# A change to a kernel

A Trainium2 kernel in raw Bass. Each change is traced through the code before it is run; then its result is given, and at the end why.

## The inputs

From the reference program:

~~~python
D_MODEL = 2048
BATCH = 1
SEQ = 256
DEPTH = 1
GDN_HEADS = 8
GDN_DK = 128
GDN_DV = 128
ML_HEADS = 4
ML_DQK = 128
ML_DV = 256
GDN_QK_W = GDN_HEADS * GDN_DK
GDN_V_W = GDN_HEADS * GDN_DV
ML_QK_W = ML_HEADS * ML_DQK
ML_V_W = ML_HEADS * ML_DV
D_MIX = GDN_V_W + ML_V_W
D_FF = 5632
CONV_WIDTH = 4
CHUNK = 64
NORM_EPS = 1e-6
GATE_SOFTCAP = 15.0
PART_SIZES = (GDN_QK_W, GDN_QK_W, GDN_V_W, GDN_V_W, GDN_HEADS, GDN_HEADS,
              ML_QK_W, ML_QK_W, ML_V_W, ML_V_W, ML_HEADS, ML_HEADS)
D_IN_PROJ = sum(PART_SIZES)
SPLIT_IDX = tuple(int(s) for s in np.cumsum(PART_SIZES)[:-1])
kernel_name = 'hybrid_gdn_mlstm_macaron_layer'
_drawn_inputs = setup_inputs
def setup_inputs(seed: int = 0) -> dict:
    key = jax.random.key(seed)
    ks = jax.random.split(key, 24)
    f32 = jnp.float32
    def normal(k, shape, scale):
        return jax.random.normal(k, shape, f32) * scale
    def gain(k, shape):
        return 1.0 + 0.02 * jax.random.normal(k, shape, f32)
    x = normal(ks[0], (BATCH, SEQ, D_MODEL), 1.0)
    ffn1_norm_w = gain(ks[1], (DEPTH, D_MODEL))
    ffn1_w_gate = normal(ks[2], (DEPTH, D_MODEL, D_FF), D_MODEL ** -0.5)
    ffn1_w_up = normal(ks[3], (DEPTH, D_MODEL, D_FF), D_MODEL ** -0.5)
    ffn1_w_down = normal(ks[4], (DEPTH, D_FF, D_MODEL), D_FF ** -0.5)
    mix_norm_w = gain(ks[5], (DEPTH, D_MODEL))
    w_in = normal(ks[6], (DEPTH, D_MODEL, D_IN_PROJ), D_MODEL ** -0.5)
    conv_w = normal(ks[7], (DEPTH, CONV_WIDTH, 2 * GDN_QK_W + GDN_V_W), CONV_WIDTH ** -0.5)
    gdn_a_log = jnp.log(jax.random.uniform(ks[8], (DEPTH, GDN_HEADS), f32, 1.0, 16.0))
    dt = jnp.exp(jax.random.uniform(ks[9], (DEPTH, GDN_HEADS), f32, math.log(1e-3), math.log(1e-1)))
    gdn_dt_bias = dt + jnp.log(-jnp.expm1(-dt))
    gdn_norm_w = gain(ks[10], (DEPTH, GDN_DV))
    ml_i_bias = normal(ks[11], (DEPTH, ML_HEADS), 0.1)
    ml_f_bias = jnp.linspace(3.0, 6.0, ML_HEADS, dtype=f32)[None, :] + normal(ks[12], (DEPTH, ML_HEADS), 0.1)
    w_out = normal(ks[13], (DEPTH, D_MIX, D_MODEL), D_MIX ** -0.5)
    ffn2_norm_w = gain(ks[14], (DEPTH, D_MODEL))
    ffn2_w_gate = normal(ks[15], (DEPTH, D_MODEL, D_FF), D_MODEL ** -0.5)
    ffn2_w_up = normal(ks[16], (DEPTH, D_MODEL, D_FF), D_MODEL ** -0.5)
    ffn2_w_down = normal(ks[17], (DEPTH, D_FF, D_MODEL), D_FF ** -0.5)
    final_norm_w = gain(ks[18], (D_MODEL,))
    return {'x': x, 'ffn1_norm_w': ffn1_norm_w, 'ffn1_w_gate': ffn1_w_gate, 'ffn1_w_up': ffn1_w_up,
            'ffn1_w_down': ffn1_w_down, 'mix_norm_w': mix_norm_w, 'w_in': w_in, 'conv_w': conv_w,
            'gdn_a_log': gdn_a_log, 'gdn_dt_bias': gdn_dt_bias, 'gdn_norm_w': gdn_norm_w,
            'ml_i_bias': ml_i_bias, 'ml_f_bias': ml_f_bias, 'w_out': w_out, 'ffn2_norm_w': ffn2_norm_w,
            'ffn2_w_gate': ffn2_w_gate, 'ffn2_w_up': ffn2_w_up, 'ffn2_w_down': ffn2_w_down,
            'final_norm_w': final_norm_w}
def setup_inputs(seed=0):
    import zlib
    import numpy as np
    out = dict(_drawn_inputs(seed))
    spreads = {}
    factors = {'gdn_norm_w': 8.0, 'ml_i_bias': 4.165, 'ffn2_norm_w': 8.0, 'final_norm_w': 2.838}
    for name, (base, spread) in spreads.items():
        noise = np.random.default_rng([zlib.crc32(name.encode()), seed]).standard_normal(out[name].shape)
        drawn = base * np.exp(spread * noise) if base else spread * noise
        out[name] = jnp.asarray(drawn.astype(out[name].dtype))
    for name, factor in factors.items():
        out[name] = (out[name] * factor).astype(out[name].dtype)
    return out
~~~

## The kernel

This version passes the check below. Parts that the changes do not touch are left out, as marked.

~~~python
from contextlib import ExitStack
import numpy as np
import concourse.bass as bass
from concourse import mybir
F32 = mybir.dt.float32
F32R = mybir.dt.float32r
ACTF = mybir.ActivationFunctionType
ALU = mybir.AluOpType
P = 128
T = 256
D = 2048
DT_ = D // P
F = 5632
UK = 4
UN = 256
BLK_A, BLK_B = 12, 10
NJD = D // UN
HG, HM = 8, 4
NQKV = 3 * HG
NREST = HG + 2 * HM + 2 * 2 * HM
NG = 2 * HG + 2 * HM
CW = 4
C = 128
NCH = T // C
# ... lines 25 to 36 left out
S_CONV = S_NORM + 4 * DT_
S_GNW = S_CONV + NQKV * CW
S_BIAS = S_GNW + 1
S_ALOG = S_BIAS + NG
S_N = S_ALOG + HG
K_ID, K_TRI, K_LOW, K_LEV = 0, P, 2 * P, 3 * P
K_N = K_LEV + len(LEVELS) * P
# ... lines 44 to 49 left out
def build(nc, stream, x, wg, small, consts, out):
    with ExitStack() as ctx:
        base = (nc.sbuf_base + 63) // 64 * 64
        cursor = [base]
        def sb(name, shape, dt, at=None):
            size = int(np.prod(shape[1:])) * 4
            size = (size + 31) // 32 * 32
            if at is None:
                at = cursor[0]
                cursor[0] += size
                assert cursor[0] <= nc.sbuf_usable_end, name
            return nc.alloc_sbuf_tensor_at(name, shape, dt, offset=at), at + size
        def sem(name):
            return ctx.enter_context(nc.semaphore(name))
# ... lines 64 to 69 stand in the diff
        hs, hs_end = sb("h_split", [P, 2 * BLK_A, 2 * T], F32R)
        qkv, _ = sb("qkv", [P, NQKV, T], F32)
        kc, _ = sb("constants", [P, K_N], F32)
        sm, _ = sb("small", [P, S_N], F32)
        rstd, _ = sb("rstd", [P, T], F32)
        ssq, _ = sb("sum_sq", [P, 2, T], F32)
# ... lines 76 to 81 stand in the diff
        sg, at = sb("gate_silu", [P, 2, T], F32)
# ... lines 83 to 90 stand in the diff
        Y, at = sb("inv_y", [P, NCH, 4, C], F32, at=at)
        Z, at = sb("inv_z", [P, NCH, 4, C], F32, at=at)
        L, at = sb("inv_l", [P, NCH, 4, C], F32, at=at)
        assert at <= hs_end
        wgf, _ = sb("wgate", [P, DT_, NG], F32, at=at - 4 * NCH * C * 4)
        raw, at = sb("conv_in", [P, 2, CW - 1 + T], F32, at=tail)
        cv, at = sb("conv_half", [P, 2, T], F32, at=at)
        cth, at = sb("conv_tanh", [P, 2, T], F32, at=at)
        M, at = sb("coupling", [P, NCH, 4, C], F32, at=both)
        DTr, at = sb("decay_t", [P, NCH, 4, C], F32, at=at)
        rhs_at = at
        R, at = sb("rhs_v", [P, NCH, 4, C], F32, at=at)
        V1, at = sb("v_tok1", [P, 4, C], F32, at=at)
        KD, at = sb("k_dec", [P, 4, C], F32, at=at)
        ER, at = sb("exp_gc_row1", [P, 4, C], F32, at=at)
        gcrow, at = sb("gc_rows", [HG, T], F32, at=at)
        mrow, at = sb("m_rows", [HM, 2, T], F32, at=at)
        gt, at = sb("gates_tok", [P, NCH, NG], F32, at=at)
        th, at = sb("tanh", [P, NCH, 2 * HM], F32, at=at)
        beta, at = sb("beta", [P, NCH, HG], F32, at=at)
        ipre, at = sb("i_pre", [P, NCH, HM], F32, at=at)
        spi, at = sb("softplus_in", [P, NCH, HG + HM], F32, at=at)
        spa, at = sb("softplus_abs", [P, NCH, HG + HM], F32, at=at)
        gl, at = sb("g_and_neg_logf", [P, NCH, HG + HM], F32, at=at)
        rate, at = sb("decay_rate", [P, HG], F32, at=at)
        cum, at = sb("cum_cols", [P, NCH, HG + HM], F32, at=at)
        egn, at = sb("neg_exp_gc", [P, NCH, HG], F32, at=at)
        acol, at = sb("a_cols", [P, NCH, HM], F32, at=at)
        dcol, at = sb("decay_to_end", [P, 4], F32, at=at)
        cursor[0] = max(ffn_end, at)
        glo, at = sb("gates_low", [NG, T], F32, at=both)
        g24, at = sb("gates_rows", [NG, T], F32, at=at)
        srow, at = sb("s_rows", [HM, T], F32, at=rhs_at)
        arow, at = sb("a_rows", [HM, T], F32, at=at)
        wgh, _ = sb("wgate_hi", [P, DT_, NG], F32R)
        wgl, _ = sb("wgate_lo", [P, DT_, NG], F32R)
        pg = ctx.enter_context(nc.psum_tensor("gemm_banks", [P, 2, 2, 512], F32))
        pp = ctx.enter_context(nc.psum_tensor("side_banks", [P, 4, 512], F32))
        ident = kc[:, K_ID:K_ID + P]
        tri, low = kc[:, K_TRI:K_TRI + P], kc[:, K_LOW:K_LOW + P]
# ... lines 131 to 134 left out
        def over(ap, n):
            return ap.rearrange("p (a m) -> p a m", a=1).to_broadcast([ap.shape[0], n, ap.shape[1]])
# ... lines 137 to 150 left out
        h_split = sem("h_split_ready")
        res_done = sem("residual_updated")
        sq_done = sem("squares_ready")
# ... lines 154 to 164 stand in the diff
        wg_split = sem("wgate_split")
        tap0 = sem("conv_tap0")
        conv_step = sem("conv_step")
        conv_tanh = sem("conv_tanh")
        qkv_done = sem("qkv_done")
        out_done = [sem(f"out_landed_{b}") for b in range(2)]
        def w_cols(n, tile):
            return sm[:, bass.ds(tile + (S_NORM + n * DT_), 1)]
        plan, normed0, u, j, m = {}, {}, 0, 0, 0
        for name, jobs, per, n_units, rounds in [
            ("ffn1_up_a", 2 * BLK_A, 2, DT_ // UK, BLK_A), ("ffn1_down_a", NJD, 2, U_DOWN_A, NJD // 2),
            ("ffn1_up_b", 2 * BLK_B, 2, DT_ // UK, BLK_B), ("ffn1_down_b", NJD, 4, U_DOWN_B, NJD // 4),
            ("in_qkv", NQKV // 2, 2, DT_ // UK, NQKV // 4), ("in_rest", NREST // 2, 2, DT_ // UK, NREST // 4),
            ("out", NJD, 2, DT_ // UK, NJD // 2),
            ("ffn2_up_a", 2 * BLK_A, 2, DT_ // UK, BLK_A), ("ffn2_down_a", NJD, 2, U_DOWN_A, NJD // 2),
            ("ffn2_up_b", 2 * BLK_B, 2, DT_ // UK, BLK_B), ("ffn2_down_b", NJD, 4, U_DOWN_B, NJD // 4),
        ]:
            assert per * rounds == jobs and per * n_units % SLOTS == 0 and u % SLOTS == 0 and j % 2 == 0
# ... lines 183 to 200 left out
        gates_mm, gates_lo, gates_sum, gates_t = sem("gates_mm"), sem("gates_low"), sem("gates_sum"), sem("gates_turned")
        gt_ready, gt_act, sp_in, sp_ln = sem("gates_biased"), sem("gates_tanh_exp"), sem("softplus_in"), sem("softplus_ln")
# ... lines 203 to 209 stand in the diff
        y_done, x_done = sem("y_updated"), sem("x_updated")
        l_ready, z_mm, z_done = sem("l_masked"), sem("z_mm"), sem("z_copied")
        yz_mm, xz_mm = sem("yz_mm"), sem("xz_mm")
        vn_mm, vn_done = sem("v_new_mm"), sem("v_new_copied")
# ... lines 214 to 221 stand in the diff
        num_mm, mh_done = sem("m_num_mm"), sem("m_h_done")
        mo_tanh, my_pre, my_hi = sem("mo_tanh"), sem("m_gated"), sem("m_y_hi")
# ... lines 224 to 226 left out
        pairs = HG // 2
        q_at, k_at, v_at = 0, HG, 2 * HG
# ... lines 229 to 232 left out
        def slot(buf, n):
            return half(buf, n).rearrange("p (a t) -> p a t", a=2)
        def tiles(buf):
            return buf[:].rearrange("p n h c -> p (n h) c")
# ... lines 237 to 240 left out
        def bank(b, h):
            return pp[:, b, h * C:(h + 1) * C]
        def gz_gate(p):
            at = (q_at if p < 2 else k_at) + p % 2 * 2
            return qkv[:, at:at + 2, :]
        sums = [(buf, n) for buf in (X, Y, Z, L) for n in range(2)]
# ... lines 247 to 333 left out
        def group_pe(pe, grp):
            h0 = 4 * grp
# ... lines 336 to 431 left out
        def mixer_act(act):
# ... lines 433 to 440 left out
            for g in range(HG):
                if g == 2:
# ... lines 443 to 447 left out
                    act.activation(spa[:], spa[:], ACTF.Exp).then_inc(act_step, 1)
                    act.wait_ge(act_step, 1)
                    act.activation(spa[:], spa[:], ACTF.Ln, bias=1.0).then_inc(sp_ln, 1)
                act.wait_ge(l2_mm, g + 1)
                act.activation(half(*sums[g]), pp[:, 2 + g % 2, :], ACTF.Ln, bias=eps[:]).then_inc(l2_ln, 1)
# ... lines 453 to 455 left out
            for b in range(4):
                act.activation(tiles(sums[2 * b][0]), tiles(sums[2 * b][0]), ACTF.Exp, scale=-0.5).then_inc(l2_std, 1)
            act.wait_ge(gc_ready, 1)
            act.activation(egn[:], cum[:, :, 0:HG], ACTF.Exp).then_inc(eg_done, 1)
# ... lines 460 to 464 left out
            for p in range(pairs):
                act.activation(slot(*sums[p]), qkv[:, v_at + 2 * p:v_at + 2 * p + 2, :], ACTF.Square).then_inc(on_sq, 1)
            for p in range(pairs):
                act.wait_ge(on_mm, p + 1)
                act.activation(half(*sums[p]), pp[:, 2 + p % 2, :], ACTF.Ln, bias=eps[:], scale=1.0 / P).then_inc(on_ln, 1)
                if p % 2:
                    yield
            act.wait_ge(on_ln, pairs)
            for b in range(2):
                act.activation(tiles(sums[2 * b][0]), tiles(sums[2 * b][0]), ACTF.Exp, scale=-0.5).then_inc(on_std, 1)
            for m in range(HM):
                act.wait_ge(me_pre, m + 1)
                act.activation(mE[m % 2], mE[m % 2], ACTF.Exp, scale=-1.0).then_inc(me_exp, 1)
                act.activation(mX[:, m % 2], pp[:, 0, T:2 * T], ACTF.Exp).then_inc(mx_exp, 1)
                act.wait_ge(mv_mm, m + 1)
                act.activation(mV[m % 2], pp[:, 2, :].rearrange("p (a c) -> p a c", a=4), ACTF.Copy).then_inc(mvt_done, 1)
                yield
# ... lines 482 to 488 stand in the diff
                mo = rest[:, mo_at + 2 * m:mo_at + 2 * m + 2, :]
                act.activation(mo, mo, ACTF.Tanh, scale=0.5).then_inc(mo_tanh, 1)
# ... lines 491 to 493 left out
                act.activation(hs[:, HG + 2 * m:HG + 2 * m + 2, 0:T], mY[m % 2], ACTF.Copy).then_inc(my_hi, 1)
                if m:
                    yield
        def group_act(act, grp):
            act.wait_ge(rb_mm, grp + 1)
            for b in range(2):
                ins = act.activation(ER[:, 2 * b:2 * b + 2], pp[:, b, :].rearrange("p (h t) -> p h t", h=2)[:, :, C:T], ACTF.Exp)
# ... lines 501 to 512 stand in the diff
            for c in range(NCH):
                ins = act.activation(half(Y, c), pp[:, c, :], ACTF.Copy)
            ins.then_inc(y1_done, 1)
            yield
            for n in range(NL):
                act.wait_ge(z_mm, grp * NL + n + 1)
                for c in range(NCH):
                    ins = act.activation(half(Z, c), pp[:, 2 + c, :], ACTF.Copy)
                ins.then_inc(z_done, 1)
# ... lines 522 to 524 left out
            act.activation(half(Z, 0), pp[:, 2, :], ACTF.Copy).then_inc(vn_done, 1)
# ... lines 526 to 528 left out
            act.wait_ge(vn_mm, 2 * grp + 2)
            act.activation(half(Z, 1), pp[:, 1, :], ACTF.Copy).then_inc(vn_done, 1)
            yield
# ... lines 532 to 543 stand in the diff
                done[0] += 1
                ins.then_inc(dve_step, 1)
                dve.wait_ge(dve_step, done[0])
            dve.wait_ge(gates_lo, 1)
            step(dve.tensor_tensor(g24[:], pp[0:NG, 0, 0:T], glo[:], ALU.add))
            dve.tensor_tensor(g24[:], g24[:], rstd[0:NG, :], ALU.mult).then_inc(gates_sum, 1)
            yield
            dve.wait_ge(gates_t, 1)
            dve.tensor_tensor(gt[:], pp[:, 1, 0:64].rearrange("p (c n) -> p c n", c=2)[:, :, 0:NG],
                              over(sm[:, S_BIAS:S_BIAS + NG], NCH), ALU.add).then_inc(gt_ready, 1)
            yield
            dve.wait_ge(gt_act, 1)
            dve.tensor_scalar(ipre[:], th[:, :, 0:HM], CAP, None, ALU.mult)
            dve.wait_ge(gt_ready, 1)
            dve.tensor_copy(spi[:, :, 0:HG], gt[:, :, 0:HG])
            step(dve.tensor_scalar(spi[:, :, HG:HG + HM], th[:, :, HM:2 * HM], -CAP, None, ALU.mult))
            dve.scalar_tensor_tensor(spa[:], spi[:], -1.0, spi[:], ALU.mult, ALU.min).then_inc(sp_in, 1)
# ... lines 561 to 565 left out
            dve.scalar_tensor_tensor(gl[:, :, 0:HG], gl[:, :, 0:HG], -1.0, over(rate[:], NCH),
                                     ALU.mult, ALU.mult).then_inc(gl_ready, 1)
# ... lines 568 to 575 left out
            dve.tensor_tensor(mrow[:, 1, :], srow[:], mrow[:, 0, :], ALU.subtract).then_inc(rows_ready, 1)
            for g in range(HG):
# ... lines 578 to 580 left out
                scale = float(P) ** -0.5 if g < HG // 2 else 1.0
                dve.scalar_tensor_tensor(qkv[:, 2 * g:2 * g + 2, :], qkv[:, 2 * g:2 * g + 2, :], scale, slot(*sums[g]),
                                         ALU.mult, ALU.mult).then_inc(l2_done, 1)
            dve.wait_ge(gc_ready, 1)
            dve.tensor_tensor(acol[:], ipre[:], cum[:, :, HG:HG + HM], ALU.add)
            dve.wait_ge(eg_done, 1)
            step(dve.scalar_tensor_tensor(egn[:], egn[:], -1.0, beta[:], ALU.mult, ALU.mult))
            yield
            for grp in range(2):
                yield from group_dve(dve, grp, step)
            yield
            yield
            for m in range(HM):
                dve.wait_ge(mb_mm, m + 1)
                e = mE[m % 2]
# ... lines 596 to 606 stand in the diff
                dve.wait_ge(mqk_mm, m + 1)
                dve.scalar_tensor_tensor(mP[m % 2], pp[:, 1, 0:3 * C], float(P) ** -0.5, e, ALU.mult, ALU.mult).then_inc(p_done, 1)
                yield
                dve.wait_ge(on_pre, m + 1)
# ... lines 611 to 613 left out
                step(dve.tensor_tensor(dn, pp[:, 1, 0:T], mX[:, m % 2], ALU.max))
                step(dve.scalar_tensor_tensor(dn, pp[:, 1, 0:T], -1.0, dn, ALU.mult, ALU.max))
                step(dve.reciprocal(dn, dn))
                dve.scalar_tensor_tensor(qkv[:, 2 * m:2 * m + 2, :], pp[:, 3, :].rearrange("p (e t) -> p e t", e=2), 0.5,
# ... lines 618 to 625 stand in the diff
                dve.wait_ge(mh_done, m + 1)
                if m >= 2:
                    dve.wait_ge(y_split, pairs + m - 1)
                dve.scalar_tensor_tensor(mY[m % 2], rest[:, mo_at + 2 * m:mo_at + 2 * m + 2, :], 1.0,
                                         qkv[:, 2 * m:2 * m + 2, :], ALU.add, ALU.mult).then_inc(my_pre, 1)
                dve.wait_ge(my_hi, m + 1)
                y = slice(HG + 2 * m, HG + 2 * m + 2)
                dve.tensor_tensor(hs[:, y, T:2 * T], mY[m % 2], hs[:, y, 0:T].bitcast(F32), ALU.subtract).then_inc(y_split, 1)
                if m:
                    yield
        def group_dve(dve, grp, step):
            h0 = 4 * grp
            dve.wait_ge(er_done, grp + 1)
# ... lines 639 to 652 stand in the diff
                ins = dve.tensor_tensor(half(DTr, c), pp[:, 2 + c, :], half(DTr, c), ALU.mult)
# ... lines 654 to 659 stand in the diff
                                                   ALU.mult, ALU.mult)
            ins.then_inc(m_done, 1)
            dve.wait_ge(m_done, grp + 1)
            step(dve.tensor_tensor(tiles(L), tiles(M), over(level(0), 8), ALU.mult))
            dve.tensor_tensor(tiles(X), over(ident, 8), tiles(L), ALU.subtract).then_inc(x1_ready, 1)
            yield
            dve.wait_ge(kt_mm, grp + 1)
# ... lines 667 to 677 stand in the diff
                if grp and n < 4:
                    dve.wait_ge(gz_tanh, 1)
                    dve.scalar_tensor_tensor(gz_gate(n), gz_gate(n), 1.0, rest[:, gz_at + 2 * n:gz_at + 2 * n + 2, :],
                                             ALU.add, ALU.mult).then_inc(gz_done, 1)
# ... lines 682 to 685 left out
                for c in range(NCH):
                    y = every_second(half(Y, c), n, 1)
                    ins = dve.tensor_tensor(y, y, every_second(pp[:, c, :], n, 1), ALU.subtract)
                ins.then_inc(y_done, 1)
                if n < NL - 1:
                    dve.wait_ge(xz_mm, grp * (NL - 1) + n + 1)
                    for c in range(NCH):
                        x_even = every_second(half(X, c), n, 0)
                        ins = dve.tensor_tensor(x_even, x_even, every_second(pp[:, 2 + c, :], n, 0), ALU.subtract)
                    ins.then_inc(x_done, 1)
                yield
            dve.wait_ge(z_mm, (grp + 1) * NL)
            dve.tensor_tensor(L[:, 1], qkv[:, q_at + h0:q_at + h0 + 4, C:T], ER[:], ALU.mult).then_inc(qd_done, 1)
# ... lines 699 to 703 left out
            for h in range(4):
                ins = dve.scalar_tensor_tensor(R[:, 1, h], bank(0, h), egn[:, 1, h0 + h:h0 + h + 1], V1[:, h],
                                               ALU.mult, ALU.add)
            ins.then_inc(r1_done, 1)
# ... lines 708 to 714 left out
        def copy_out(dve, h0, c):
            o = qkv[:, v_at + h0:v_at + h0 + 4, c * C:(c + 1) * C]
# ... lines 717 to 719 left out
        def _(sp):
            x_dram = x.rearrange("(k p) t -> p k t", p=P)
            sp.dma_start(sm[:], small).then_inc(small_in, 16)
            for s in range(STAGES):
                sp.dma_start(res[:, 4 * s:4 * s + 4, :], x_dram[:, 4 * s:4 * s + 4, :]).then_inc(x_in[s], 16)
# ... lines 725 to 728 left out
                    sp.dma_start(st[:, s].rearrange("p k n -> p (k n)"),
                                 stream[bass.ds(i * STAGES + s, 1)].rearrange("u p n -> (u p) n")).then_inc(staged[s], 16)
# ... lines 731 to 737 stand in the diff
        def _(pool):
            pool.wait_ge(unit_done, SLOTS + 4)
# ... lines 740 to 744 left out
        def _(pe):
            def job(i, name, jj, rhs, before_unit, side):
                u0, j0, per, n_units, _ = plan[name]
                pe.wait_ge(bank_free, i * per + (j0 + jj + 1))
                for u in range(n_units):
                    g = jj * n_units + u
                    s = g % SLOTS
                    pe.wait_ge(split, i * (per * n_units) + (STAGES + u0 + g + 1))
                    before_unit(jj, u)
                    for n in range(2):
                        for k in range(UK):
                            kt, last = u * UK + k, u == n_units - 1 and k == UK - 1
                            cols = slice(n * P, (n + 1) * P)
# ... lines 758 to 763 left out
            def phase(name, rhs, before_unit, side=iter(()), norm=None):
                for i in rounds_of(pe, name):
                    for jj in range(plan[name][2]):
                        job(i, name, jj, rhs, before_unit, side)
                        if norm is not None and isinstance(i, int) and i == jj == 0:
                            total_squares(norm)
# ... lines 770 to 786 left out
            def ffn(n, norm, block0):
                phase(f"ffn{n}_up_a", xs, after_norm(norm), norm=norm)
                phase(f"ffn{n}_down_a", hs, after_blocks(block0))
                phase(f"ffn{n}_up_b", xs, after_norm(norm))
                phase(f"ffn{n}_down_b", hs, after_blocks(block0 + BLK_A))
# ... lines 792 to 795 left out
            side = mixer_pe(pe)
# ... lines 797 to 803 left out
        def _(act):
            def split_unit(i, per_round, g):
# ... lines 806 to 810 left out
                act.activation(whi[:, s], st[:, s], ACTF.Copy).then_inc(hi_ready, 1)
            def phase(name, scale, finish, side=iter(()), beside_norm=None):
                u0, j0, per, n_units, rounds = plan[name]
                late = 1 if name == "in_rest" else 2
                for i in rounds_of(act, name):
                    for jj in range(per):
                        first = u0 + jj * n_units + SLOTS
                        for u in range(n_units - late):
                            split_unit(i, per * n_units, first + u)
                            next(side, None)
                        act.wait_ge(unit_done, i * (per * n_units) + (SLOTS + u0 + (jj + 1) * n_units))
                        act.activation(tmp[:, jj % 2], pg[:, jj % 2, :, T:2 * T], ACTF.Copy, scale=scale).then_inc(lo_copied, 1)
                        if beside_norm and isinstance(i, int) and i == jj == 0:
                            beside_norm()
                        for u in range(n_units - late, n_units):
                            split_unit(i, per * n_units, first + u)
                            next(side, None)
                        if finish:
                            finish(i, jj)
            def block_finish(name, block0):
                def finish(i, jj):
                    if jj == 0:
                        act.wait_ge(normed, i * 2 + (normed0[name] + 1))
                        act.activation(sg[:], gsum[:], ACTF.Tanh, scale=0.5).then_inc(gate_tanh, 1)
                    else:
                        act.wait_ge(h_ready, i + (block0 + 1))
                        act.activation(hs[:, bass.ds(i * 2, 2), 0:T], hp[:], ACTF.Copy).then_inc(h_hi, 1)
                return finish
            def residual_finish(name, r0, q0, n):
                per = plan[name][2]
                def finish(i, jj):
                    act.wait_ge(res_done, i * per + (r0 + jj + 1))
                    if n < 3:
                        for e in range(2):
# ... lines 845 to 850 stand in the diff
                act.activation(xs[:, t, 0:T], res[:, t, :], ACTF.Copy,
                               scale=w_cols(n, tile)).then_inc(x_hi, 1)
            def norm(n):
                act.wait_ge(ssq_mm, n + 1)
# ... lines 855 to 877 stand in the diff
                for n in range(2):
                    tap = sm[:, bass.ds(i * (4 * CW) + (S_CONV + (2 * jj + n) * CW + CW - 1), 1)]
                    ins = act.activation(cv[:, n], raw[:, n, CW - 1:CW - 1 + T], ACTF.Copy, scale=tap)
                ins.then_inc(tap0, 1)
                act.wait_ge(conv_step, i * (2 * (CW - 1)) + (jj + 1) * (CW - 1))
                act.activation(cth[:], cv[:], ACTF.Tanh).then_inc(conv_tanh, 1)
            def norm_and_gate_weights():
                norm(1)
                act.wait_ge(wg_in, 16)
                act.activation(wgh[:], wgf[:], ACTF.Copy).then_inc(wg_hi, 1)
            phase("in_qkv", 1.0, qkv_finish, beside_norm=norm_and_gate_weights)
            side = mixer_act(act)
            phase("in_rest", 1.0, None, side)
            for _ in side:
                pass
            phase("out", 1.0, residual_finish("out", 2 * NJD, NJD, 2))
            ffn(2, BLK_A + BLK_B, 3 * NJD, 2 * NJD, 2, 3)
            norm(3)
        @block.vector
        def _(dve):
            def split_unit(i, per_round, g):
# ... lines 899 to 902 left out
                dve.tensor_tensor(wlo[:, s], st[:, s], whi[:, s].bitcast(F32), ALU.subtract).then_inc(split, 1)
            def evacuate(i, jj, name, add):
                j0, per = plan[name][1:3]
                dve.wait_ge(lo_copied, i * per + (j0 + jj + 1))
                ins, total = add(i, jj, pg[:, jj % 2, :, 0:T], tmp[:, jj % 2])
                ins.then_inc(bank_free, 1)
# ... lines 909 to 913 left out
            def phase(name, add, finish, side=iter(()), beside_norm=None):
                u0, j0, per, n_units, rounds = plan[name]
                late = 1 if name == "in_rest" else 2
                for i in rounds_of(dve, name):
                    for jj in range(per):
                        first = u0 + jj * n_units + SLOTS
                        for u in range(n_units - late):
                            split_unit(i, per * n_units, first + u)
                            next(side, None)
                        evacuate(i, jj, name, add)
                        if beside_norm and isinstance(i, int) and i == jj == 0:
                            beside_norm()
                        for u in range(n_units - late, n_units):
                            split_unit(i, per * n_units, first + u)
                            next(side, None)
                        if finish:
                            finish(i, jj)
            def add_gate_or_up(i, jj, hi, lo):
                total = (gsum if jj == 0 else usum)[:]
                return dve.tensor_tensor(total, hi, lo, ALU.add), total
            def block_finish(name, block0):
                def finish(i, jj):
                    if jj == 0:
                        dve.wait_ge(gate_tanh, i + (block0 + 1))
                        dve.scalar_tensor_tensor(sg[:], sg[:], 1.0, gsum[:], ALU.add, ALU.mult).then_inc(gate_act, 1)
                    else:
                        dve.wait_ge(gate_act, i + (block0 + 1))
                        dve.wait_ge(h_split, i + (block0 + 1))
                        dve.wait_ge(normed, i * 2 + (normed0[name] + 2))
                        dve.scalar_tensor_tensor(hp[:], sg[:], 0.5, usum[:], ALU.mult, ALU.mult).then_inc(h_ready, 1)
                        dve.wait_ge(h_hi, i + (block0 + 1))
                        t = bass.ds(i * 2, 2)
                        dve.tensor_tensor(hs[:, t, T:2 * T], hp[:], hs[:, t, 0:T].bitcast(F32),
                                          ALU.subtract).then_inc(h_split, 1)
                return finish
            def add_scaled(scale):
                return lambda i, jj, hi, lo: (dve.scalar_tensor_tensor(gsum[:], hi, scale, lo, ALU.mult, ALU.add), gsum[:])
            def clear_squares(n):
                dve.memset(ssq[:], 0.0).then_inc(ssq_part, 1)
                dve.wait_ge(ssq_part, n * (NJD + 1) + 1)
            def residual_finish(name, r0, q0, n):
                j0, per = plan[name][1:3]
                def finish(i, jj):
                    dve.wait_ge(bank_free, i * per + (2 + j0 + jj + 1))
                    t = bass.ds(i * 2 * per + 2 * jj, 2)
                    dve.tensor_tensor(res[:, t, :], res[:, t, :], gsum[:], ALU.add).then_inc(res_done, 1)
                    dve.wait_ge(res_done, i * per + (r0 + jj + 1))
                    if n is not None:
                        if n < 3:
                            for e in range(2):
                                dve.wait_ge(x_hi, i * (2 * per) + (n * DT_ + 2 * jj + e + 1))
                                ins = remainder(n, i * (2 * per) + (2 * jj + e))
                            ins.then_inc(x_ready, 1)
                        dve.wait_ge(sq_done, i * per + (q0 + jj + 1))
                        dve.tensor_tensor(ssq[:], ssq[:], sq[:], ALU.add).then_inc(ssq_part, 1)
                        dve.wait_ge(ssq_part, i * per + (n * (NJD + 1) + 1 + jj + 1))
                return finish
            def remainder(n, tile):
# ... lines 972 to 979 stand in the diff
                phase(f"ffn{n}_down_b", add_scaled(0.5),
                      residual_finish(f"ffn{n}_down_b", jobs0 + NJD, squares0, norm_after))
            dve.memset(ones_t[:], 1.0).then_inc(fills, 1)
            dve.memset(eps[:], EPS).then_inc(fills, 1)
# ... lines 984 to 987 left out
            for q in range(4):
                for e in range(4):
                    dve.wait_ge(x_hi, 4 * q + e + 1)
                    ins = remainder(0, 4 * q + e)
# ... lines 992 to 1004 stand in the diff
            dve.wait_ge(fills, 5)
            def add_qkv(i, jj, hi, lo):
                total = raw[:, :, CW - 1:CW - 1 + T]
                return dve.tensor_tensor(total, hi, lo, ALU.add), total
            def qkv_finish(i, jj):
                job = i * 2 + (jj + 1)
                dve.wait_ge(tap0, job)
                for w in range(1, CW):
                    for n in range(2):
                        tap = sm[:, bass.ds(i * (4 * CW) + (S_CONV + (2 * jj + n) * CW + CW - 1 - w), 1)]
                        ins = dve.scalar_tensor_tensor(cv[:, n], raw[:, n, CW - 1 - w:CW - 1 - w + T], tap, cv[:, n],
                                                       ALU.mult, ALU.add)
                    ins.then_inc(conv_step, 1)
# ... lines 1018 to 1020 left out
                dve.scalar_tensor_tensor(qkv[:, bass.ds(i * 4 + 2 * jj, 2), :], cth[:], 1.0, cv[:],
                                         ALU.add, ALU.mult).then_inc(qkv_done, 1)
            def add_rest(i, jj, hi, lo):
                total = rest[:, bass.ds(i * 4 + 2 * jj, 2), :]
                return dve.tensor_tensor(total, hi, lo, ALU.add), total
            def gate_weights():
                dve.wait_ge(wg_hi, 1)
                dve.tensor_tensor(wgl[:], wgf[:], wgh[:].bitcast(F32), ALU.subtract).then_inc(wg_split, 1)
            phase("in_qkv", add_qkv, qkv_finish, beside_norm=gate_weights)
            side = mixer_dve(dve)
            phase("in_rest", add_rest, None, side)
            for _ in side:
                pass
            clear_squares(2)
            phase("out", add_scaled(1.0), residual_finish("out", 2 * NJD, NJD, 2))
# ... lines 1036 to 1047 stand in the diff
        w = w[rows, cols]
        return w.reshape(w.shape[0] // (UK * P), UK, P, w.shape[1] // UN, UN).transpose(3, 0, 2, 1, 4)
    def flat(u):
        return u.reshape(-1, P, UK * UN)
    def ffn(n):
        gate, up, down = (a[f"ffn{n}_w_{x}"][0] for x in ("gate", "up", "down"))
        parts = []
        for first, blocks in ((0, BLK_A), (BLK_A, BLK_B)):
            f = slice(first * UN, (first + blocks) * UN)
            every = slice(None)
            parts.append(flat(np.stack([units(gate, every, f), units(up, every, f)], axis=1)))
            parts.append(flat(units(down, f, every)))
        return parts
# ... lines 1061 to 1092 left out
~~~

## The check

Each version is built for the chip and then run in the instruction-level simulator with its race detector on. The run must end, and the outputs must be finite and agree with the reference within bounds. A version can fail by a data race, a semaphore race, a deadlock, NaN or inf, wrong values, a read of memory that it has not written, or a refusal by the build. The simulator fills memory that was never written with NaN and refuses most reads of bytes that still belong to an earlier tile.

## Change 1, to the kernel above

~~~diff
--- before.py
+++ after.py
@@ -64,6 +64,7 @@
         st, _ = sb("stage", [P, STAGES, UK, UN], F32)
         whi, _ = sb("w_hi", [P, SLOTS, UK, UN], F32R)
         wlo, _ = sb("w_lo", [P, SLOTS, UK, UN], F32R)
+        xs_at = cursor[0]
         xs, _ = sb("x_split", [P, DT_, 2 * T], F32R)
         res, _ = sb("residual", [P, DT_, T], F32)
         hs_at = cursor[0]
@@ -76,6 +77,7 @@
         ones_t, _ = sb("ones", [P, P], F32)
         ones = ones_t[:]
         eps, _ = sb("eps", [P, 1], F32)
+        warm, _ = sb("first_use_of_act", [P, 1], F32)
         tmp, _ = sb("low_part", [P, 2, 2, T], F32)
         both = cursor[0]
         gsum, at = sb("gate_sum", [P, 2, T], F32)
@@ -83,8 +85,9 @@
         usum, at = sb("up_sum", [P, 2, T], F32)
         hp, at = sb("h_full", [P, 2, T], F32)
         sq, at = sb("squares", [P, 2, T], F32)
-        nt, at = sb("normed", [P, 2, 4, T], F32)
         ffn_end = at
+        xq, _ = sb("x_squares", [P, DT_, T], F32, at=hs_at)
+        fin, _ = sb("result", [P, DT_, T], F32, at=xs_at)
         rest, at = sb("rest", [P, NREST, T], F32, at=hs_at)
         tail = at
         X, at = sb("inv_x", [P, NCH, 4, C], F32, at=at)
@@ -154,11 +157,13 @@
         ssq_part = sem("sum_sq_added")
         x_sq = sem("x_squares_ready")
         ssq_mm = sem("sum_sq_total")
+        x_sq_sum = sem("x_squares_sum")
         ln_done = sem("ln_sum_sq")
         rstd_done = sem("rstd_ready")
         normed = sem("sum_normed")
         x_hi = sem("x_hi_ready")
         x_ready = sem("x_split_ready")
+        gained = sem("final_gain_applied")
         t_ready = sem("final_norm_ready")
         fills = sem("constants_filled")
         wg_hi = sem("wgate_hi_ready")
@@ -203,7 +208,7 @@
         gl_ready, cum_mm, rows_ready, gc_ready = sem("g_ready"), sem("cum_sums_mm"), sem("rows_ready"), sem("gc_cols_ready")
         eg_done = sem("exp_gc_done")
         l2_sq, l2_mm, l2_ln, l2_std, l2_done = sem("l2_squares"), sem("l2_sums"), sem("l2_ln"), sem("l2_rstd"), sem("l2_done")
-        rb_mm, rb_diff, rb_pre, er_done, dec_exp = sem("gc_on_all_mm"), sem("gc_minus_gc"), sem("gc_differences"), sem("exp_gc_row"), sem("decay_exp")
+        rb_mm, rb_diff, rb_pre, er_done, dec_exp, dtr_done, m_low = sem("gc_on_all_mm"), sem("gc_minus_gc"), sem("gc_differences"), sem("exp_gc_row"), sem("decay_exp"), sem("decay_t_masked"), sem("decay_masked")
         qk_mm, at_done, kk_mm, m_done = sem("qk_mm"), sem("attn_done"), sem("kk_mm"), sem("coupling_done")
         vt_mm, v_done, kt_mm, kd_done = sem("v_turned"), sem("v_scaled"), sem("k_turned"), sem("k_dec_done")
         x1_ready, y1_mm, y1_done = sem("x1_ready"), sem("x1_turned"), sem("y1_copied")
@@ -214,8 +219,8 @@
         s1_mm, s1_done, ks_mm, r1_done, qd_done = sem("state_mm"), sem("state_copied"), sem("k_state_mm"), sem("r1_done"), sem("q_dec_done")
         o_mm, o_done = sem("o_mm"), sem("o_copied")
         gz_tanh, gz_done = sem("gz_tanh"), sem("gz_gate_done")
-        on_sq, on_mm, on_ln, on_std, on_pre, on_hi = (sem("o_squares"), sem("o_sums"), sem("o_ln"), sem("o_rstd"),
-                                                      sem("o_gated"), sem("y_hi"))
+        on_sq, on_mm, on_ln, on_std, on_scaled, on_pre, on_hi = (sem("o_squares"), sem("o_sums"), sem("o_ln"), sem("o_rstd"),
+                                                                 sem("o_scaled"), sem("o_gated"), sem("y_hi"))
         y_split = sem("y_split_ready")
         mb_mm, me_pre, me_exp, mx_exp = sem("m_on_all_mm"), sem("m_differences"), sem("m_weights_exp"), sem("m_floor_exp")
         mqk_mm, p_done, mv_mm, mvt_done = sem("m_qk_mm"), sem("p_done"), sem("m_v_turned"), sem("m_v_copied")
@@ -482,7 +487,8 @@
                 for p in y_pairs(m):
                     act.wait_ge(on_pre, p + 1)
                     act.wait_ge(gz_done if p < 2 else mqk_mm, HM)
-                    act.activation(hs[:, 2 * p:2 * p + 2, 0:T], qkv[:, v_at + 2 * p:v_at + 2 * p + 2, :], ACTF.Copy).then_inc(on_hi, 1)
+                    act.activation(hs[:, 2 * p:2 * p + 2, 0:T], qkv[:, v_at + 2 * p:v_at + 2 * p + 2, :], ACTF.Copy,
+                                   scale=sm[:, S_GNW:S_GNW + 1]).then_inc(on_hi, 1)
                 yield
             for m in range(HM):
                 act.wait_ge(normed, mv_jobs + m + 1)
@@ -501,12 +507,17 @@
             ins.then_inc(er_done, 1)
             yield
             act.wait_ge(rb_pre, grp + 1)
-            act.activation(tiles(DTr), tiles(DTr), ACTF.Exp).then_inc(dec_exp, 1)
+            act.activation(tiles(M), tiles(M), ACTF.Exp).then_inc(dec_exp, 1)
             if grp:
                 for p in range(pairs):
                     ins = act.activation(gz_gate(p), rest[:, gz_at + 2 * p:gz_at + 2 * p + 2], ACTF.Tanh, scale=0.5)
                 ins.then_inc(gz_tanh, 1)
             yield
+            act.wait_ge(vt_mm, grp + 1)
+            for h in range(4):
+                act.activation(R[:, 0, h], bank(2, h), ACTF.Copy, scale=beta[:, 0, 4 * grp + h:4 * grp + h + 1])
+                ins = act.activation(V1[:, h], bank(3, h), ACTF.Copy, scale=beta[:, 1, 4 * grp + h:4 * grp + h + 1])
+            ins.then_inc(v_done, 1)
             yield
             yield
             act.wait_ge(y1_mm, grp + 1)
@@ -532,12 +543,21 @@
             yield
         def mixer_pool(pool):
             for grp in range(2):
+                pool.wait_ge(dtr_done, grp + 1)
+                pool.tensor_tensor(tiles(M), tiles(M), over(low, 8), ALU.mult).then_inc(m_low, 1)
                 for n in range(NL):
                     if n == 0:
                         pool.wait_ge(x1_ready, grp + 1)
                     else:
                         pool.wait_ge(z_mm, grp * NL + n)
                     pool.tensor_tensor(tiles(L), tiles(M), over(level(n + 1), 2 * 4), ALU.mult).then_inc(l_ready, 1)
+            pool.wait_ge(gz_done, pairs)
+            for p in range(pairs):
+                o = qkv[:, v_at + 2 * p:v_at + 2 * p + 2, :]
+                pool.wait_ge(on_std, p // 2 + 1)
+                pool.tensor_tensor(o, o, slot(*sums[p]), ALU.mult).then_inc(on_scaled, 1)
+                pool.wait_ge(on_scaled, p + 1)
+                pool.tensor_tensor(o, o, gz_gate(p), ALU.mult).then_inc(on_pre, 1)
         done = [0]
         def mixer_dve(dve):
             def step(ins):
@@ -596,11 +616,6 @@
                 dve.tensor_scalar(e[:, 0:T], pp[:, 0, 0:T], acol[:, 0, m:m + 1], 0.0, ALU.subtract, ALU.max)
                 dve.tensor_scalar(e[:, T:3 * C], pp[:, 0, C:T], acol[:, 1, m:m + 1], 0.0, ALU.subtract,
                                   ALU.max).then_inc(me_pre, 1)
-                o = qkv[:, v_at + 2 * m:v_at + 2 * m + 2, :]
-                dve.wait_ge(on_std, m // 2 + 1)
-                step(dve.tensor_tensor(o, o, slot(*sums[m]), ALU.mult))
-                dve.scalar_tensor_tensor(o, o, sm[:, S_GNW:S_GNW + 1], gz_gate(m),
-                                         ALU.mult, ALU.mult).then_inc(on_pre, 1)
                 diag = e.rearrange("p (a c) -> p a c", a=3)[:, 0:3:2]
                 dve.wait_ge(me_exp, m + 1)
                 step(dve.tensor_tensor(diag, diag, over(tri, 2), ALU.mult))
@@ -618,8 +633,9 @@
                                          over(dn, 2), ALU.mult, ALU.mult).then_inc(mh_done, 1)
                 for p in y_pairs(m):
                     dve.wait_ge(on_hi, p + 1)
-                    dve.tensor_tensor(hs[:, 2 * p:2 * p + 2, T:2 * T], qkv[:, v_at + 2 * p:v_at + 2 * p + 2, :],
-                                      hs[:, 2 * p:2 * p + 2, 0:T].bitcast(F32), ALU.subtract).then_inc(y_split, 1)
+                    dve.scalar_tensor_tensor(hs[:, 2 * p:2 * p + 2, T:2 * T], qkv[:, v_at + 2 * p:v_at + 2 * p + 2, :],
+                                             sm[:, S_GNW:S_GNW + 1], hs[:, 2 * p:2 * p + 2, 0:T].bitcast(F32),
+                                             ALU.mult, ALU.subtract).then_inc(y_split, 1)
                 yield
             for m in range(HM):
                 dve.wait_ge(mo_tanh, m + 1)
@@ -639,14 +655,14 @@
             for c in range(NCH):
                 rows = pp[:, 0:2, :].rearrange("p b (h t) -> p (b h) t", h=2)[:, :, c * C:(c + 1) * C]
                 cols = cum[:, c, h0:h0 + 4].rearrange("p (h a) -> p h a", a=1).to_broadcast([P, 4, C])
-                ins = dve.tensor_tensor(DTr[:, c], rows, cols, ALU.subtract)
+                ins = dve.tensor_tensor(M[:, c], rows, cols, ALU.subtract)
             ins.then_inc(rb_diff, 1)
             dve.wait_ge(rb_diff, grp + 1)
-            dve.scalar_tensor_tensor(tiles(DTr), tiles(DTr), -1.0, tiles(DTr), ALU.mult, ALU.min).then_inc(rb_pre, 1)
+            dve.scalar_tensor_tensor(tiles(M), tiles(M), -1.0, tiles(M), ALU.mult, ALU.min).then_inc(rb_pre, 1)
             yield
             dve.wait_ge(dec_exp, grp + 1)
-            step(dve.tensor_tensor(tiles(M), tiles(DTr), over(low, 8), ALU.mult))
-            step(dve.tensor_tensor(tiles(DTr), tiles(DTr), over(tri, 8), ALU.mult))
+            dve.tensor_tensor(tiles(DTr), tiles(M), over(tri, 8), ALU.mult).then_inc(dtr_done, 1)
+            dve.wait_ge(dtr_done, grp + 1)
             step(dve.tensor_copy(dcol[:], DTr[:, 0, :, C - 1]))
             dve.wait_ge(qk_mm, grp + 1)
             for c in range(NCH):
@@ -654,6 +670,7 @@
             ins.then_inc(at_done, 1)
             yield
             dve.wait_ge(kk_mm, grp + 1)
+            dve.wait_ge(m_low, grp + 1)
             for c in range(NCH):
                 for h in range(4):
                     ins = dve.scalar_tensor_tensor(M[:, c, h], bank(c, h), beta[:, c, h0 + h:h0 + h + 1], M[:, c, h],
@@ -667,11 +684,6 @@
             for h in range(4):
                 ins = dve.tensor_scalar(KD[:, h], bank(0, h), dcol[:, h:h + 1], None, ALU.mult)
             ins.then_inc(kd_done, 1)
-            dve.wait_ge(vt_mm, grp + 1)
-            for h in range(4):
-                dve.tensor_scalar(R[:, 0, h], bank(2, h), beta[:, 0, h0 + h:h0 + h + 1], None, ALU.mult)
-                ins = dve.tensor_scalar(V1[:, h], bank(3, h), beta[:, 1, h0 + h:h0 + h + 1], None, ALU.mult)
-            ins.then_inc(v_done, 1)
             yield
             yield
             for n in range(NL):
@@ -731,7 +743,7 @@
             for q in range(DT_ // 4):
                 sp.wait_ge(t_ready, q + 1)
                 sp.dma_start(out[q * 4 * P:(q + 1) * 4 * P, :].rearrange("(k p) t -> p k t", p=P),
-                             nt[:, q % 2]).then_inc(out_done[q % 2], 16)
+                             fin[:, 4 * q:4 * q + 4, :]).then_inc(out_done[q % 2], 16)
             for b in range(2):
                 sp.wait_ge(out_done[b], 16 * (DT_ // 8))
         @block.gpsimd
@@ -845,6 +857,9 @@
                             round_x(n, i * (2 * per) + (2 * jj + e))
                     act.activation(sq[:], res[:, bass.ds(i * (2 * per) + 2 * jj, 2), :],
                                    ACTF.Square).then_inc(sq_done, 1)
+                    if n == 3:
+                        for tile in range(i * 2 * per + 2 * jj, i * 2 * per + 2 * jj + 2):
+                            act.activation(fin[:, tile], res[:, tile, :], ACTF.Copy, scale=w_cols(3, tile)).then_inc(gained, 1)
                 return finish
             def round_x(n, tile):
                 t = bass.ds(tile, 1)
@@ -855,23 +870,27 @@
                 act.activation(rstd[:], pp[:, 0, 0:T], ACTF.Ln, bias=eps[:], scale=1.0 / D).then_inc(ln_done, 1)
                 act.wait_ge(ln_done, n + 1)
                 act.activation(rstd[:], rstd[:], ACTF.Exp, scale=-0.5).then_inc(rstd_done, 1)
-            def ffn(n, block0, jobs0, squares0, norm_before, norm_after):
-                phase(f"ffn{n}_up_a", 1.0, block_finish(f"ffn{n}_up_a", block0), beside_norm=lambda: norm(norm_before))
+            def ffn(n, block0, jobs0, squares0, norm_before, norm_after, side=iter(())):
+                phase(f"ffn{n}_up_a", 1.0, block_finish(f"ffn{n}_up_a", block0), side, lambda: norm(norm_before))
                 phase(f"ffn{n}_down_a", 0.5, None)
                 phase(f"ffn{n}_up_b", 1.0, block_finish(f"ffn{n}_up_b", block0 + BLK_A))
                 phase(f"ffn{n}_down_b", 0.5, residual_finish(f"ffn{n}_down_b", jobs0 + NJD, squares0, norm_after))
+            act.wait_ge(fills, 2)
+            act.activation(warm[:], eps[:], ACTF.Copy)
             act.wait_ge(small_in, 16)
             for q in range(4):
                 act.wait_ge(x_in[q], 16)
                 for e in range(4):
                     round_x(0, 4 * q + e)
                 split_unit(0, 0, q)
-            for q in range(4):
-                if q >= 2:
-                    act.wait_ge(ssq_part, 1 + 2 * (q - 1))
-                act.activation(nt[:, q % 2], res[:, 4 * q:4 * q + 4, :], ACTF.Square).then_inc(x_sq, 1)
-            act.wait_ge(fills, 2)
-            ffn(1, 0, 0, 0, 0, 1)
+            def square_x():
+                for q in range(4):
+                    act.activation(xq[:, 4 * q:4 * q + 4, :], res[:, 4 * q:4 * q + 4, :], ACTF.Square).then_inc(x_sq, 1)
+                    if q:
+                        yield
+            side = square_x()
+            next(side)
+            ffn(1, 0, 0, 0, 0, 1, side)
             act.wait_ge(fills, 5)
             def qkv_finish(i, jj):
                 act.wait_ge(normed, i * 2 + (normed0["in_qkv"] + jj + 1))
@@ -972,8 +991,8 @@
                 t = bass.ds(tile, 1)
                 return dve.scalar_tensor_tensor(xs[:, t, T:2 * T], res[:, t, :], w_cols(n, tile), xs[:, t, 0:T].bitcast(F32),
                                                 ALU.mult, ALU.subtract)
-            def ffn(n, block0, jobs0, squares0, norm_after):
-                phase(f"ffn{n}_up_a", add_gate_or_up, block_finish(f"ffn{n}_up_a", block0))
+            def ffn(n, block0, jobs0, squares0, norm_after, side=iter(())):
+                phase(f"ffn{n}_up_a", add_gate_or_up, block_finish(f"ffn{n}_up_a", block0), side)
                 phase(f"ffn{n}_down_a", add_scaled(0.5), residual_finish(f"ffn{n}_down_a", jobs0, None, None))
                 phase(f"ffn{n}_up_b", add_gate_or_up, block_finish(f"ffn{n}_up_b", block0 + BLK_A))
                 clear_squares(norm_after)
@@ -992,13 +1011,20 @@
                     if e % 2:
                         ins.then_inc(x_ready, 1)
                 split_unit(0, 0, q)
-            clear_squares(0)
-            for q in range(4):
-                dve.wait_ge(x_sq, q + 1)
-                for e in range(2):
-                    dve.tensor_tensor(ssq[:], ssq[:], nt[:, q % 2, 2 * e:2 * e + 2], ALU.add).then_inc(ssq_part, 1)
-                    dve.wait_ge(ssq_part, 1 + 2 * q + e + 1)
-            ffn(1, 0, 0, 0, 1)
+            def sum_x_squares():
+                dve.wait_ge(x_sq, 2)
+                dve.tensor_tensor(xq[:, 0:4], xq[:, 0:4], xq[:, 4:8], ALU.add).then_inc(x_sq_sum, 1)
+                yield
+                for q in range(2, 4):
+                    dve.wait_ge(x_sq, q + 1)
+                    dve.wait_ge(x_sq_sum, q - 1)
+                    dve.tensor_tensor(xq[:, 0:4], xq[:, 0:4], xq[:, 4 * q:4 * q + 4], ALU.add).then_inc(x_sq_sum, 1)
+                    if q == 2:
+                        yield
+                dve.wait_ge(x_sq_sum, 3)
+                dve.tensor_tensor(ssq[:], xq[:, 0:2], xq[:, 2:4], ALU.add).then_inc(ssq_part, NJD + 1)
+                yield
+            ffn(1, 0, 0, 0, 1, sum_x_squares())
             dve.tensor_scalar(sm[:, S_CONV:S_GNW + 1], sm[:, S_CONV:S_GNW + 1], 0.5, None, ALU.mult).then_inc(fills, 1)
             dve.memset(raw[:, 0, 0:CW - 1], 0.0).then_inc(fills, 1)
             dve.memset(raw[:, 1, 0:CW - 1], 0.0).then_inc(fills, 1)
@@ -1036,12 +1062,9 @@
             ffn(2, BLK_A + BLK_B, 3 * NJD, 2 * NJD, 3)
             dve.wait_ge(rstd_done, 4)
             for q in range(DT_ // 4):
-                if q >= 2:
-                    dve.wait_ge(out_done[q % 2], 16 * (q // 2))
-                for k in range(4):
-                    ins = dve.scalar_tensor_tensor(nt[:, q % 2, k], res[:, 4 * q + k, :], w_cols(3, 4 * q + k), rstd[:],
-                                                   ALU.mult, ALU.mult)
-                ins.then_inc(t_ready, 1)
+                dve.wait_ge(gained, 4 * (q + 1))
+                y = fin[:, 4 * q:4 * q + 4, :]
+                dve.tensor_tensor(y, y, over(rstd[:], 4), ALU.mult).then_inc(t_ready, 1)
 def lay_out(inputs):
     a = {k: np.asarray(v) for k, v in inputs.items()}
     def units(w, rows, cols):
~~~

### Trace

1. Hunks in order.
- `xs_at` marks x_split; `warm` is new, 4 bytes wide. `nt` is removed; `xq` lies at `hs_at`, `fin` at `xs_at`.
- New semaphores: `x_sq_sum`, `gained`, `dtr_done`, `m_low`, `on_scaled`.
- Act's `on_hi` copy gains a scale column of `sm`.
- `group_act`: the exponential runs on M instead of DTr; Act writes R[:, 0] and V1 from banks 2 and 3, then increments `v_done`.
- `mixer_pool`: M times `low`; then the o scaling and gating, in place in qkv.
- `mixer_dve` and `group_dve`: that gating and the v scaling are removed, the `y_split` remainder becomes scaled, M holds the differences, `dtr_done` and `m_low` appear.
- Output DMA reads `fin`; Act fills `fin` when n == 3; DVE multiplies it by rstd at the end.
- First norm: Act's squares go to `xq` through generator `square_x`; DVE adds them in generator `sum_x_squares`, both passed as `side` to ffn1_up_a.

2. Spaces. `xq` takes 16 * 256 * 4 = 16,384 bytes a partition, and h_split 24 * 512 * 4 = 49,152, so it fits at `hs_at`. `fin` takes 16,384 and x_split 16 * 512 * 4 = 32,768. `nt` drops 8,192 from the ffn overlay while `warm` adds a padded 32 bytes. Space does not grow materially.

3. M's earlier write. In group 1 DVE writes M at `rb_diff`. Could Pool still be reading M for group 0? DVE ends group 0 only after `dve.wait_ge(z_mm, (grp + 1) * NL)`, and the last Z product consumes Pool's last L. Group 0's M overlays glo and g24, which were consumed before `gates_t`. DVE reads M into DTr, then `dtr_done` lets Pool multiply M by `low`, and `m_low` precedes DVE's coupling update. The M chain is ordered.

4. v scaling on Act. R[:, 0] and V1 were last used in group 0 before `vn_mm` reached 2, which Act waited on. Act's `rb_pre` wait follows DVE's beta work, since DVE's stepped `egn` reads beta earlier. Bank reuse after `v_done` is in left-out PE lines. Nothing printed contradicts it.

5. Pool gating. `gz_done` reaches 4 from n = 0..3 of group 1, matching `pairs`. For p = 0 Pool waits `on_std` 1, scales o, waits `on_scaled` 1, gates and raises `on_pre` to 1; for p = 3 it waits `on_std` 2 and `on_scaled` 4. DVE writes qkv[:, 0:2] for m = 0, which is gate 0's place; the retained `dve.wait_ge(on_pre, m + 1)` stands before it. Operands are SBUF, legal for GpSimd. The gain now enters both `on_hi` and the remainder, so the two halves still sum to the gated value.

6. The first norm's total. The old code cleared ssq and raised `ssq_part` to 1 + 8 = 9 before ffn1 began. The new code raises it by `NJD + 1` = 9 at once, so the later `clear_squares(1)` wait of 10 still agrees. The removed block finished before `ffn(1, ...)`; the new one is spread through the phase. Does it finish early enough?

7. Act by hand. `next(side)` before ffn: q = 0 does not yield, so q = 0 and q = 1 are squared and `x_sq` = 2. In ffn1_up_a, n_units = 16 / 4 = 4 and late = 2. At jj = 0, u = 0 splits and squares q = 2 (`x_sq` 3); u = 1 splits and squares q = 3 (`x_sq` 4). Act then waits for the job's units, writes tmp, increments `lo_copied`, and runs `beside_norm()`. That is `norm(0)`, whose first line is `act.wait_ge(ssq_mm, n + 1)`. Splits of units SLOTS + 2 and SLOTS + 3 are issued only after it.

8. DVE by hand, same phase; no `next` precedes it.
- u = 0: split, then the first next: `dve.wait_ge(x_sq, 2)`, the first add, yield.
- u = 1: split, then the second next: q = 2 waits `x_sq` 3 and `x_sq_sum` 1, adds, and yields at `if q == 2: yield`.
- `range(n_units - late)` ends here. DVE calls `evacuate(0, 0, ...)`.
- u = 2: `split_unit(i, per * n_units, first + u)` comes first, and only afterwards the third next, which holds q = 3, the write of ssq and `.then_inc(ssq_part, NJD + 1)`.

So ssq is written after DVE's split of unit SLOTS + 2.

9. Can that split run? It computes `wlo[:, s], st[:, s], whi[:, s].bitcast(F32)`, so it needs the whi that Act writes for this unit with `.then_inc(hi_ready, 1)`. Step 7 places that Act write behind `norm(0)`. The exact wait is in left-out lines, but the data dependence is printed. The left-out tail of `evacuate` may also wait on rstd; if so DVE stops even sooner, on the same missing total.

10. Can PE break it? PE calls `total_squares(norm)` after job 0 of ffn1_up_a. Its body is left out, but it supplies `ssq_mm` from the squares total, which for n = 0 is produced solely by DVE's third next. `ssq_part` is still 0 then, as `clear_squares(0)` is gone. The chain is a ring: Act's norm(0) on PE's total, PE's total on DVE's ssq, DVE's ssq behind its split of SLOTS + 2, that split on Act's whi, and Act's whi behind norm(0). The queues are in order: the Trainium skill's PSUM page calls the ScalarE and VectorE queues strict FIFO. Earlier squares cannot help, as all four are already present.

11. Remaining places. `warm` reads eps after `fills` 2, which memsets raise before any blocked work. For `fin`, Act writes tile after tile in ffn2_down_b, 16 increments in all if unrolled; x_split's last use is in ffn2_up_b. DVE waits `gained` 4, 8, 12, 16. Neither is reached.

12. Forecast. The mixer and output changes look ordered, but the first norm is met earliest. The third side step of DVE lies one split too late, making a ring of waits independent of timing. The one reservation is the left-out bodies of `total_squares`, `evacuate` and `split_unit`. A hang in the first round of ffn1_up_a is expected.

Verdict before the run: it deadlocks (chance of passing: 5 in 100).

### Result

The version deadlocked.

~~~text
DeadlockException: Deadlock detected!
simulate(): machine quiescent with 16 timeline(s) still parked — deadlock:
  Core 0: DVE waits for ACT, ACT waits for PE, PE waits for DVE.
  The program has branches, so an instruction said to be still to come may never run.
  Core 0: DVE is stuck at I-6907 (EventSemaphore, just before kernel.py:932): rstd_ready (Sem128) is 0 and must be >= 1. ACT I-5131 (Activation, kernel.py:872) would add 1, but comes 2 instructions after I-5129, where ACT is stuck; 3 more instructions would add to it.
  Core 0: ACT is stuck at I-5129 (Activation, kernel.py:870): sum_sq_total (Sem125) is 0 and must be >= 1. PE I-299 (Matmult, kernel.py:798) would add 1, but comes 1 instruction after I-298, where PE is stuck; 3 more instructions would add to it.
  Core 0: PE is stuck at I-298 (Matmult, kernel.py:797): sum_sq_added (Sem123) is 0 and must be >= 9. DVE I-6915 (TensorTensor, kernel.py:1025) would add 9, but comes 6 instructions after I-6907, where DVE is stuck; 17 more instructions 
~~~

## Why change 1 failed

Another version passed the same check. Against the failing version:

~~~diff
--- before.py
+++ after.py
@@ -1024,7 +1024,9 @@
                 dve.wait_ge(x_sq_sum, 3)
                 dve.tensor_tensor(ssq[:], xq[:, 0:2], xq[:, 2:4], ALU.add).then_inc(ssq_part, NJD + 1)
                 yield
-            ffn(1, 0, 0, 0, 1, sum_x_squares())
+            side = sum_x_squares()
+            next(side)
+            ffn(1, 0, 0, 0, 1, side)
             dve.tensor_scalar(sm[:, S_CONV:S_GNW + 1], sm[:, S_CONV:S_GNW + 1], 0.5, None, ALU.mult).then_inc(fills, 1)
             dve.memset(raw[:, 0, 0:CW - 1], 0.0).then_inc(fills, 1)
             dve.memset(raw[:, 1, 0:CW - 1], 0.0).then_inc(fills, 1)
~~~

The failing version moves DVE's first sum of squares into the generator `sum_x_squares`, which needs three `next` calls to reach `dve.tensor_tensor(ssq[:], xq[:, 0:2], xq[:, 2:4], ALU.add).then_inc(ssq_part, NJD + 1)`. In ffn1_up_a, n_units is 4 and `late` is 2, so `for u in range(n_units - late)` gives only two calls before `evacuate(i, jj, name, add)`. DVE then parks at I-6907 on `rstd_ready` >= 1. Act's increment of it lies in `norm`, behind `act.wait_ge(ssq_mm, n + 1)`; PE's increment of `ssq_mm` (`sum_sq_total`) comes after PE's wait for `sum_sq_added` >= 9; and the 9 comes from DVE's third generator step, I-6915, six instructions after I-6907. DVE, Act and PE thus wait in a ring.

The repair calls `next(side)` before `ffn`, so the two calls ahead of `evacuate` are the second and third. The add into ssq, raising `ssq_part` to 9, is then issued before DVE waits for rstd. This cures the cycle. Before the change, the removed loop finished the sum before `ffn(1, 0, 0, 0, 1)`.

A chip would hang as well (not run): each engine has its own instruction stream, and the Trainium skill's hang page names an unsatisfiable set of semaphore waits as a usual cause. The deciding rule, program order on each engine against the waits, comes from the code and the message.

The trace in hindsight. Steps 8 and 10 decided it: two `next` calls before `evacuate`, with the write of ssq in the third.

Step 9 placed the blocking point at the split of unit SLOTS + 2 and offered the tail of `evacuate` only as an alternative. The message settles that: DVE stops at I-6907 on `rstd_ready`, which is the alternative. Step 10's "DVE's ssq behind its split of SLOTS + 2, that split on Act's whi" is therefore not the reported ring; the edge runs straight to Act's rstd.

Step 10 guessed PE's wait in the left-out `total_squares`; the message confirms `sum_sq_added` >= 9. Step 4 left bank reuse to left-out PE lines; the passing version keeps those lines and passed.

To carry over. When straight-line work becomes a generator stepped from inside a loop, count the `next` calls made before the first wait that depends on its last step, separately on each engine.
